# A change to a kernel

A Trainium2 kernel in Tile for eight cores. Each change is traced through the code before it is run; then its result is given, and at the end why.

## The inputs

From the reference program:

~~~python
D_MODEL = 2048
BATCH = 1
SEQ = 256
DEPTH = 2
N_MIXERS = 2
N_LAYERS_A = (DEPTH + N_MIXERS - 1) // N_MIXERS
N_LAYERS_B = DEPTH // N_MIXERS
CHUNK = 64
EPS = 1e-6
A_HEADS = 8
A_DV = D_MODEL // A_HEADS
A_DK = A_DV // 2
A_QK = A_HEADS * A_DK
A_V = A_HEADS * A_DV
A_IN = 2 * A_QK + 2 * A_V + 4 * A_HEADS
B_EXPAND = 128
B_HEADS = D_MODEL // B_EXPAND
B_DK = B_EXPAND
B_DV = D_MODEL // B_HEADS
B_F = B_HEADS * B_DK
B_V = B_HEADS * B_DV
B_IN = 3 * B_F + 2 * B_V
D_FF = 5504
CONV_W = 3
kernel_name = "hybrid_mlstm_hgrn2_convglu_encoder"
_drawn_inputs = setup_float32
def setup_float32(seed: int = 0) -> dict:
    key = jax.random.key(0)
    ks = jax.random.split(key, 20)
    f32 = jnp.float32
    nrm = lambda k, shape, scale: jax.random.normal(k, shape, f32) * scale
    i_bias = -3.0 + 0.1 * jax.random.normal(ks[0], (N_LAYERS_A, 2, A_HEADS), f32)
    f_bias = jnp.linspace(3.0, 6.0, A_HEADS, dtype=f32) + 0.1 * jax.random.normal(ks[1], (N_LAYERS_A, 2, A_HEADS), f32)
    b_gate = jnp.stack([i_bias[:, 0], f_bias[:, 0], i_bias[:, 1], f_bias[:, 1]], axis=1).reshape(N_LAYERS_A, 4 * A_HEADS)
    return {
        "x": jax.random.normal(ks[2], (BATCH, SEQ, D_MODEL), f32),
        "norm_mix_g": 1.0 + nrm(ks[3], (DEPTH, D_MODEL), 0.02),
        "norm_ffn_g": 1.0 + nrm(ks[4], (DEPTH, D_MODEL), 0.02),
        "mlstm_w_in": nrm(ks[5], (N_LAYERS_A, D_MODEL, A_IN), D_MODEL ** -0.5),
        "mlstm_b_gate": b_gate,
        "mlstm_head_g": 1.0 + nrm(ks[6], (N_LAYERS_A, A_V), 0.02),
        "mlstm_w_out": nrm(ks[7], (N_LAYERS_A, A_V, D_MODEL), A_V ** -0.5),
        "hgrn_w_in": nrm(ks[8], (N_LAYERS_B, D_MODEL, B_IN), D_MODEL ** -0.5),
        "hgrn_lb": nrm(ks[9], (DEPTH, B_F), 0.5),
        "hgrn_head_g": 1.0 + nrm(ks[10], (N_LAYERS_B, B_V), 0.02),
        "hgrn_w_out": nrm(ks[11], (N_LAYERS_B, B_V, D_MODEL), B_V ** -0.5),
        "ffn_w_up": nrm(ks[12], (DEPTH, D_MODEL, 2 * D_FF), D_MODEL ** -0.5),
        "ffn_conv_w": nrm(ks[13], (DEPTH, CONV_W, D_FF), CONV_W ** -0.5),
        "ffn_conv_b": nrm(ks[14], (DEPTH, D_FF), 0.02),
        "ffn_w_down": nrm(ks[15], (DEPTH, D_FF, D_MODEL), D_FF ** -0.5),
        "final_g": 1.0 + nrm(ks[16], (D_MODEL,), 0.02),
    }
def setup_float32(seed=0):
    import zlib
    import numpy as np
    out = dict(_drawn_inputs(seed))
    spreads = {}
    factors = {'mlstm_head_g': 3.77,
     'hgrn_head_g': 21.318,
     'ffn_conv_b': 3.556,
     'final_g': 8.444,
     'norm_ffn_g': 3.522}
    for name, (base, spread) in spreads.items():
        noise = np.random.default_rng([zlib.crc32(name.encode()), seed]).standard_normal(out[name].shape)
        drawn = base * np.exp(spread * noise) if base else spread * noise
        out[name] = __import__('jax').numpy.asarray(drawn.astype(out[name].dtype))
    for name, factor in factors.items():
        out[name] = (out[name] * factor).astype(out[name].dtype)
    return out
def setup_inputs():
    return {k: jnp.asarray(v).astype(jnp.bfloat16) for k, v in setup_float32(0).items()}
~~~

## The kernel

This version passes the check below. Parts that the changes do not touch are left out, as marked.

~~~python
import ml_dtypes
import numpy as np
import concourse.bass as bass
from concourse import mybir
ALL = ("core_a", "core_b", "hbm")
G8 = [list(range(8))]
BF = mybir.dt.bfloat16
F32 = mybir.dt.float32
U8 = mybir.dt.uint8
AF = mybir.ActivationFunctionType
ALU = mybir.AluOpType
AX = mybir.AxisListType
T = 256
D = 2048
FF = 688
EPS = 1e-6
HS_LEVELS = [128, 64, 32, 16, 8, 4, 2]
IN_PIECES = [[(0, 128), (128, 256)], [(0, 129), (129, 256)]]
OUT_PIECES = [[(0, 127), (127, 256)], [(0, 128), (128, 256)]]
def input_shard_spec():
    return {
        "norm_ffn_g": (None, ALL),
# ... lines 23 to 46 left out
    cb = np.concatenate([np.eye(128), np.eye(128)[::-1], pre, pre.T] + tmat[0] + tmat[1], axis=1).astype(ml_dtypes.bfloat16)
# ... lines 48 to 65 left out
class Arena:
    serial = 0
    def __init__(self, pool, base, size):
        self.pool, self.base, self.size = pool, base, size
        self.reset()
    def reset(self):
        self.used, self.slots = 0, {}
        Arena.serial += 1
        self.gen = Arena.serial
    def tile(self, shape, dt, name, tag=None, bufs=1):
        key = tag or name
        if key not in self.slots:
            n = 1
            for d in shape[1:]:
                n *= d
            n = (n * {BF: 2, F32: 4, U8: 1}[dt] + 31) // 32 * 32
            self.slots[key] = self.base + self.used
            self.used += n * bufs
            assert self.used <= self.size, (key, self.base, self.used, self.size)
        return self.pool.tile(
            list(shape), dt, name=name, tag=f"{key}_{self.base}_{self.gen}", bufs=bufs, offset=self.slots[key]
        )
def kernel(tc, ins, outs):
    nc = tc.nc
    cb_np, cf_np, um_np = _constants()
    cb_d = nc.inline_tensor(cb_np, name="cb_d")
    cf_d = nc.inline_tensor(cf_np, name="cf_d")
    um_d = nc.inline_tensor(um_np, name="um_d")
    V, S, P, TE, SP = nc.vector, nc.scalar, nc.gpsimd, nc.tensor, nc.sync
    with tc.sbuf_pool(name="sb", bufs=1) as pool, tc.psum_pool(name="ps", bufs=8) as pp:
# ... lines 96 to 105 left out
        def ps(shape=(128, 512), dt=F32):
            return pp.tile(list(shape), dt, name="ps", tag="ps")
        def view(t, off, dims):
            a = t[:]
            return bass.AP(a.tensor, a.offset + off, [list(a.ap[0])] + [list(d) for d in dims])
        def gate(dma, inst):
            tc.add_manual_dep(
                dma.ins,
                inst.ins.name,
                mybir.DependencyInfo(mybir.DependencyClass.Sync, mybir.DependencyReason.DATA),
                reason="load order",
            )
# ... lines 118 to 121 left out
        vr = wp.tile([80, 128], BF, name="vr")
        V.memset(vr[:], 0.0)
        bg = wp.tile([128, 32], BF, name="bg")
# ... lines 125 to 128 left out
        for l in range(2):
            P.dma_start(vr[32 + 15 * l : 47 + 15 * l, :], ins["ffn_conv_w"][l, :, 0:640].rearrange("j (r p) -> j r p", p=128))
        P.dma_start(vr[62:68, 0:48], ins["ffn_conv_w"][:, :, 640:688].rearrange("l j p -> (l j) p"))
        P.dma_start(vr[68:78, :], ins["ffn_conv_b"][:, 0:640].rearrange("l (r p) -> l r p", p=128))
        P.dma_start(vr[78:80, 0:48], ins["ffn_conv_b"][:, 640:688])
        P.dma_start(vr[28:32, :], ins["hgrn_lb"].rearrange("l (r p) -> l r p", p=128))
        P.dma_start(vr[22:24, :], row(ins["final_g"][:], 2))
        P.dma_start(vr[26:28, :], row(ins["hgrn_head_g"][0], 2))
        xt = arenas["wdn"].tile([128, 2, D], BF, name="xt")
        for tt in range(2):
            SP.dma_start(xt[:, tt, :], ins["x"][0, tt * 128 : tt * 128 + 128, :])
        cb = wp.tile([128, 20 * 128], BF, name="cb")
        cf = wp.tile([128, 384 + 258], F32, name="cf")
        um = wp.tile([128, 6 * 256], U8, name="um")
        row = lambda a, n: a.rearrange("(r p) -> r p", p=128)
        vra = wp.tile([16, 128], BF, name="vra")
        SP.dma_start(cb[:, 0:512], cb_d[:, 0:512])
        SP.dma_start(vra[:], row(ins["norm_mix_g"][0], 16))
        pid = SP.partition_id()
        mw = ins["mlstm_w_in"][0].rearrange("(k p) c -> p k c", p=128)
        wvg = rA.tile([128, 16, 288], BF, name="wvg")
        wq = rA.tile([128, 16, 128], BF, name="wq")
        wk = rA.tile([128, 16, 128], BF, name="wk")
        wo = rA.tile([128, 16, 256], BF, name="wo")
        SP.dma_start(wvg[:, :, 256:288], mw[:, :, 6144:6176])
        for kg in range(4):
            k = slice(4 * kg, 4 * kg + 4)
            SP.dma_start(wvg[:, k, 0:256], mw[:, k, bass.ds(2048 + pid * 256, 256)])
        SP.dma_start(wq[:], mw[:, :, bass.ds(pid * 128, 128)])
        SP.dma_start(cf[:], cf_d[:, :])
        SP.dma_start(wk[:], mw[:, :, bass.ds(1024 + pid * 128, 128)])
        for kg in range(2):
            k = slice(8 * kg, 8 * kg + 8)
            SP.dma_start(wo[:, k, :], mw[:, k, bass.ds(4096 + pid * 256, 256)])
        xo = ph.tile([128, 2, 256], BF, name="xo")
        SP.dma_start(xo[:], ins["x"][0, :, bass.ds(pid * 256, 256)].rearrange("(t p) c -> p t c", p=128))
        SP.dma_start(vr[20:22, :], row(ins["norm_mix_g"][1, bass.ds(pid * 256, 256)], 2))
        def load_wout(src, after=None):
            t = arenas["wout"].tile([128, 16, 256], BF, name="wout")
            for kg in range(2):
                k = slice(8 * kg, 8 * kg + 8)
                d = SP.dma_start(t[:, k, :], src.rearrange("(k p) c -> p k c", p=128)[:, k, :])
                if after is not None:
                    gate(d, after)
            return t
        def new_up():
            arenas["wup"].reset()
            t = arenas["wup"].tile([128, 16, 2 * FF], BF, name="wup")
            rem = arenas["wup"].tile([128, 16, 112], BF, name="wrem")
            V.memset(rem[:, :, 48:64], 0.0)
            return t, rem
        def copy_remainders(up):
            t, rem = up
            for half in range(2):
                V.tensor_copy(rem[:, :, half * 64 : half * 64 + 48], t[:, :, half * FF + 640 : half * FF + 688])
        def load_up(t, l, half, kgs=range(4), after=None):
            src = ins["ffn_w_up"][l].rearrange("(k p) c -> p k c", p=128)
            for kg in kgs:
                k = slice(4 * kg, 4 * kg + 4)
                d = SP.dma_start(t[0][:, k, half * FF : half * FF + FF], src[:, k, bass.ds(half * 5504 + pid * FF, FF)])
                if after is not None:
                    gate(d, after)
        def load_down(l, after=None):
            arenas["wdn"].reset()
            t = arenas["wdn"].tile([128, 5, D], BF, name="wdn")
            src = ins["ffn_w_down"][l]
            for m in range(6):
                d = SP.dma_start(t[:, m, :] if m < 5 else wdr[0:48, :], src[m * 128 : min(m * 128 + 128, FF), :])
                if after is not None:
                    gate(d, after)
            return t
# ... lines 200 to 205 left out
        onesb = wp.tile([128, 1], BF, name="onesb")
        V.memset(onesb[:], 1.0)
        onesm = wp.tile([128, 128], BF, name="onesm")
        V.memset(onesm[:], 1.0)
        onesf = wp.tile([128, 256], F32, name="onesf")
        V.memset(onesf[:], 1.0)
        epst = wp.tile([128, 1], F32, name="epst")
        V.memset(epst[:], EPS)
        mhalf = wp.tile([128, 2], F32, name="mhalf")
        V.memset(mhalf[:], -0.5)
        gz = com.tile([128, 2, 2, 2, 2, 2], BF, name="gz")
        V.memset(gz[:], 0.0)
        gT = com.tile([128, 6, T], BF, name="gT")
        V.memset(gT[:, 5, :], 0.0)
        wdr = wp.tile([128, D], BF, name="wdr")
        V.memset(wdr[:], 0.0)
        asb = com.tile([128, 6, 258], BF, name="asb")
        V.memset(asb[:], 0.0)
        v1 = ph.tile([128, 2, 258], BF, name="v1")
        V.memset(v1[:, :, 256:258], 1.0)
        wps = ps()
        for _ in range(36):
            TE.matmul(wps[:, 0:128], onesm[:], onesm[:], start=True, stop=True)
        ga = wp.tile([128, 16], F32, name="ga")
        ga_ps = ps((128, 1024), BF)
        ssq0 = ph.tile([128, 2], F32, name="ssq0")
        junk = arenas["wdn"].tile([128, D], BF, name="junk")
        rs0 = ph.tile([128, 2], F32, name="rs0")
        hn0 = rA.tile([128, 16, T], BF, name="hn0")
        pts = [ps((128, 1024), BF) for _ in range(4)]
        for tt in range(2):
# ... lines 237 to 242 left out
        for tt in range(2):
# ... lines 244 to 252 left out
        vec = wp.tile([128, 80], F32, name="vec")
        col = lambda c, n=1: vec[:, c : c + n]
        hg = wp.tile([128, 4], F32, name="hg")
        lb = wp.tile([128, 2], F32, name="lb")
        oml2 = wp.tile([128, 2], F32, name="oml2")
        omln2 = wp.tile([128, 2], F32, name="omln2")
        lbp = wp.tile([128, 2], F32, name="lbp")
        def small_vectors():
            vt_ps = ps((128, 1024), BF)
            TE.transpose(vt_ps[:, 0:80], vr[:], idb[0:80, 0:80])
            V.tensor_copy(vec[:], vt_ps[:, 0:80])
            V.tensor_scalar(hg[:], col(24, 4), 0.5, None, ALU.mult)
        def lower_bounds():
            V.tensor_tensor(lb[:], col(30, 2), col(28, 2), ALU.subtract)
            S.activation(lb[:], lb[:], AF.Tanh, scale=0.5)
            V.tensor_scalar(lb[:], lb[:], 0.5, 0.5, ALU.mult, ALU.add)
            V.tensor_scalar(oml2[:], lb[:], -0.5, 0.5, ALU.mult, ALU.add)
            V.tensor_scalar(omln2[:], lb[:], 0.5, -0.5, ALU.mult, ALU.add)
            V.tensor_scalar(lbp[:], lb[:], 0.5, 0.5, ALU.mult, ALU.add)
        hT = com.tile([128, 2, T], F32, name="hT")
        def own_residual():
            pt = ps((128, 1024), BF)
            for ft in range(2):
                for tt in range(2):
                    o = ft * 256 + tt * 128
                    TE.transpose(pt[:, o : o + 128], xo[:, tt, ft * 128 : ft * 128 + 128], idb)
            V.tensor_copy(hT[:].rearrange("p f t -> p (f t)"), pt[:, 0:512])
        wout_m = load_wout(ins["mlstm_w_out"][0])
        wup0 = new_up()
        load_up(wup0, 0, 1)
        def warm(n):
            wps = ps()
            for _ in range(n):
                TE.matmul(wps[:, 0:256], onesm[:], cb[:, 0:256], start=True, stop=True)
        def gather(name, src, n, stream):
            w = (n + 15) // 16 * 16
            buf = com.tile([128, 8, 264], BF, name="xch", tag="xch" + stream, bufs=2)
            dst = buf[:, :, 0:n]
            with tc.collective(replica_groups=G8, shared_outs=[dst], sems=1, stream=stream) as cc:
                inc = cc.remote_dma_broadcast_einops(dst, src, remote_sem=cc.sems[0], repeat="R p f -> S p R f")
                cc.wait_inc(cc.sems[0], inc, acquire=[dst])
            return buf
        def alltoall(name, src, n, stream):
            buf = com.tile([128, 8, 264], BF, name="xch", tag="xch" + stream, bufs=2)
            dst = buf[:, :, 0:n]
            with tc.collective(replica_groups=G8, shared_outs=[dst], sems=1, stream=stream) as cc:
                inc = cc.remote_dma_broadcast_einops(dst, src, remote_sem=cc.sems[0], rearrange="R p S f -> S p R f")
                cc.wait_inc(cc.sems[0], inc, acquire=[dst])
            return buf
        def send_h(lo, hi, gcol, stream):
            n = hi - lo
            n0, n1 = min(n, 128), n - 128
            pay = com.tile([128, 264], BF, name="pay", tag="pay" + stream, bufs=2)
            sq = com.tile([128, 2, 130], BF, name="sq", tag="sq" + stream, bufs=2)
            S.activation(sq[:, :, 0:n], hT[:, :, lo:hi], AF.Square)
            sv = pay[:, 2 * n : 2 * n + 4]
            V.memset(sv, 0.0)
            V.tensor_scalar(pay[:, 0:n], hT[:, 0, lo:hi], col(gcol), None, ALU.mult)
            V.tensor_scalar(pay[:, n : 2 * n], hT[:, 1, lo:hi], col(gcol + 1), None, ALU.mult)
            def finish():
                sp_ = ps()
                for ft in range(2):
                    TE.matmul(sp_[0:n0, 0:1], sq[:, ft, 0:n0], onesb[:], start=ft == 0, stop=ft == 1)
                if n1 > 0:
                    for ft in range(2):
                        TE.matmul(sp_[0:n1, 1:2], sq[:, ft, 128:n], onesb[:], start=ft == 0, stop=ft == 1)
                last = None
                for c in range(2 if n1 > 0 else 1):
                    m = n1 if c else n0
                    V.tensor_copy(sv[0:m, 2 * c : 2 * c + 1], sp_[0:m, c : c + 1])
                    last = V.tensor_tensor(
                        sv[0:m, 2 * c + 1 : 2 * c + 2], sp_[0:m, c : c + 1], sv[0:m, 2 * c : 2 * c + 1], ALU.subtract
                    )
                return gather("h", pay[:, 0 : 2 * n + 4], 2 * n + 4, stream), last
            return finish
        arrived = {}
        def token_rstd(buf, n, stream):
            rs = com.tile([128, 2], F32, name="rs", tag="rs" + stream, bufs=2)
            sv = buf[:, :, 2 * n : 2 * n + 4].rearrange("p r (c a) -> p c r a", a=2)
            arrived["h" + stream] = V.tensor_reduce(rs[:], sv, AX.XY, ALU.add)
            V.tensor_scalar(rs[:], rs[:], 1.0 / D, EPS, ALU.mult, ALU.add)
            P.tensor_tensor(rs[:], rs[:], mhalf[:], ALU.pow)
            return rs
        def row_rstd(buf, lo, hi, rbc, stream):
            n = hi - lo
            rs = token_rstd(buf, n, stream)
            dg = com.tile([128, 128], F32, name="dg", tag="dg" + stream, bufs=1)
            n0 = min(n, 128)
            V.tensor_scalar(dg[:], idf, rs[:, 0:1], None, ALU.mult)
            bp = ps()
            TE.matmul(bp[:, 0:n0], onesf[0:n0, 0:128], dg[0:n0, 0:n0], start=True, stop=True)
            if n > 128:
                TE.matmul(bp[:, 128:n], onesf[0 : n - 128, 0:128], rs[0 : n - 128, 1:2], start=True, stop=True)
            S.copy(rbc[:, lo:hi], bp[:, 0:n])
        def out_proj(yall, wout, lo, hi):
            n = hi - lo
            def half(ft):
                op = ps()
                for k in range(16):
                    TE.matmul(
                        op[:, 0:n],
                        wout[:, k, ft * 128 : ft * 128 + 128],
                        yall[:, k // 2, (k % 2) * n : (k % 2) * n + n],
                        start=k == 0,
                        stop=k == 15,
                    )
                V.tensor_tensor(hT[:, ft, lo:hi], hT[:, ft, lo:hi], op[:, 0:n], ALU.add)
            return half
        def mixer_end(yall, wout, gcol, l):
            a, b = [out_proj(yall[j], wout, *IN_PIECES[l][j]) for j in range(2)]
            a(0)
            a(1)
            fa = send_h(*IN_PIECES[l][0], gcol, "A")
            b(0)
            ha, _ = fa()
            b(1)
            fb = send_h(*IN_PIECES[l][1], gcol, "B")
            hb, last = fb()
            warm(13)
            return [ha, hb], last
        def head_stats(num, nseg):
            w = 256 // nseg
            ss = com.tile([128, 2], F32, name="ss", tag="ss", bufs=2)
            jk = ph.tile([128, 256], BF, name="jk", tag="jk", bufs=2)
            for s in range(nseg):
                S.activation(jk[:, s * w : s * w + w], num[:, s * w : s * w + w], AF.Square, accum_out=ss[:, s : s + 1])
            P.tensor_scalar(ss[:, 0:nseg], ss[:, 0:nseg], 1.0 / w, EPS, ALU.mult, ALU.add)
            P.tensor_tensor(ss[:, 0:nseg], ss[:, 0:nseg], mhalf[:, 0:nseg], ALU.pow)
            return ss
        def head_scale(num, ss, nseg):
            w = 256 // nseg
            yn = ph.tile([128, 256], F32, name="yn", tag="yn", bufs=2)
            for s in range(nseg):
                o, i = yn[:, s * w : s * w + w], num[:, s * w : s * w + w]
                if s:
                    S.activation(o, i, AF.Copy, scale=ss[:, s : s + 1])
                else:
                    V.tensor_scalar(o, i, ss[:, s : s + 1], None, ALU.mult)
            return yn
        def head_send(yns, gate, l):
            yps = []
            for j in range(2):
                yp = ps()
                for vt in range(2):
                    TE.transpose(yp[:, vt * 128 : vt * 128 + 128], yns[j][:, vt * 128 : vt * 128 + 128], idf)
                yps.append(yp[:, 0:256].rearrange("p (v t) -> p v t", v=2))
            warm(13)
            out = []
            for p, (lo, hi) in enumerate(IN_PIECES[l]):
                yt = ph.tile([128, 2, 129], BF, name="yt", tag="yt", bufs=2)
                yv = yt[:].rearrange("p v t -> p (v t)")[:, 0 : 2 * (hi - lo)]
                yo = yv.rearrange("p (v t) -> p v t", v=2)
                for j in range(2):
                    a, b = max(lo, j * 128), min(hi, j * 128 + 128)
                    if a < b:
                        V.tensor_tensor(
                            yo[:, :, a - lo : b - lo], yps[j][:, :, a - j * 128 : b - j * 128], gate[:, :, a:b], ALU.mult
                        )
                out.append(gather("y", yv, 2 * (hi - lo), "AB"[p]))
            return out
        def log_sigmoid_parts(dst, src, tmp):
            S.activation(tmp, src, AF.Abs)
            S.activation(tmp, tmp, AF.Exp, scale=-1.0)
            S.activation(tmp, tmp, AF.Ln, bias=1.0)
            V.scalar_tensor_tensor(dst, src, 0.0, tmp, ALU.min, ALU.subtract)
# ... lines 418 to 426 left out
        g4 = ph.tile([128, 2, 4], F32, name="g4")
        mine = lambda a: a.rearrange("p (j h) -> p j h", j=4)[:, :, bass.ds(pidv, 1)]
        for tt in range(2):
# ... lines 430 to 432 left out
        lft = ph.tile([128, 2, 2], F32, name="lft")
        lfs = ph.tile([128, 2, 2], F32, name="lfs")
# ... lines 435 to 445 left out
        for tt in range(2):
# ... lines 447 to 454 left out
        u_t = ph.tile([128, 2, 2], F32, name="u_t")
# ... lines 456 to 461 left out
        rbc0 = ph.tile([128, T], F32, name="rbc0")
        dgs = []
        for tt in range(2):
            dg = com.tile([128, 128], F32, name="dg", tag="dg" + "AB"[tt])
# ... lines 466 to 478 left out
        Br = ph.tile([2, T], F32, name="Br")
        ur = ph.tile([2, T], F32, name="ur")
        Mr = ph.tile([2, T], F32, name="Mr")
        mr = ph.tile([2, T], F32, name="mr")
# ... lines 483 to 486 left out
        mrr = ph.tile([2, T], F32, name="mrr")
# ... lines 488 to 493 left out
        for tt in range(2):
            TE.matmul(prb[:, tt * 128 : tt * 128 + 128], onesf[:, 0:128], dgs[tt][:], start=True, stop=True)
        S.copy(rbc0[:], prb[:, 0:T])
        for tt in range(2):
# ... lines 498 to 503 left out
        for j in range(2):
            dt_ = ph.tile([128, 3, 128], F32, name="dt_", tag="dt_", bufs=2)
            for b, (d, i) in enumerate(blocks[j]):
# ... lines 507 to 510 left out
                else:
                    V.tensor_scalar(dt_[:, b, :], nm, u, 0.0, ALU.add, ALU.min)
            S.activation(dt_[:], dt_[:], AF.Exp)
            dts.append(dt_)
        qs = ph.tile([128, T], BF, name="qs")
        ks = ph.tile([128, T], BF, name="ks")
        V.scalar_tensor_tensor(qs[:], pq[:, 0:T], 128.0**-0.5, rbc0[:], ALU.mult, ALU.mult)
        V.tensor_tensor(ks[:], pk[:, 0:T], rbc0[:], ALU.mult)
        S.preload_act_table_set("gelu_and_others")
        oraw = rA.tile([128, 2, T], F32, name="oraw")
        gate_m = rA.tile([128, 2, T], F32, name="gate_m")
        pqk = ps()
        sTs = [None, None]
        def scores():
            for i in range(2):
                TE.matmul(pqk[:, i * 256 : i * 256 + 256], ks[:, i * 128 : i * 128 + 128], qs[:], start=True, stop=True)
            for j in range(2):
                sT = sTs[j] = ph.tile([128, 3, 128], BF, name="sT", tag="sT", bufs=2)
                for b, (d, i) in enumerate(blocks[j]):
                    o = i * 256 + j * 128
                    V.tensor_tensor(sT[:, b, :], dts[j][:, b, :], pqk[:, o : o + 128], ALU.mult)
        em_t = ph.tile([128, 2, 2], F32, name="em_t")
        def floors():
            ptm = ps()
            for d in range(2):
                for tt in range(2):
                    c = d * 2 + tt
                    TE.matmul(
                        ptm[:, c : c + 1], (mr, mrr)[d][:, tt * 128 : tt * 128 + 128], sel[0:2, 256 + d : 257 + d], start=True, stop=True
                    )
            V.tensor_scalar(em_t[:].rearrange("p d t -> p (d t)"), ptm[:, 0:4], -1.0, 85.0, ALU.mult, ALU.min)
            S.activation(em_t[:], em_t[:], AF.Exp)
        pns = [[None, None], [None, None]]
        def attend_m(j):
            for d in range(2):
                bl = [b for b in range(3) if blocks[j][b][0] == d]
                pn = pns[j][d] = ps()
                for n_, b in enumerate(bl):
                    TE.matmul(
                        pn[:, 0:257], sTs[j][:, b, :], v1[:, blocks[j][b][1], 0:257], start=n_ == 0, stop=n_ == len(bl) - 1
                    )
        stats = []
        ysums = []
        def divide():
            rr = ph.tile([128, 2, 2], F32, name="rr")
            ysums.extend(ph.tile([128, 256], F32, name=f"ysum{j}") for j in range(2))
            for j in range(2):
                for d in range(2):
                    S.activation(rr[:, d, j : j + 1], pns[j][d][:, 256:257], AF.Abs)
            V.tensor_tensor(rr[:], rr[:], em_t[:], ALU.max)
            V.reciprocal(rr[:], rr[:])
            for j in range(2):
                S.activation(ysums[j][:], pns[j][0][:, 0:256], AF.Copy, scale=rr[:, 0, j : j + 1])
                V.scalar_tensor_tensor(ysums[j][:], pns[j][1][:, 0:256], rr[:, 1, j : j + 1], ysums[j][:], ALU.mult, ALU.add)
            stats.extend(head_stats(ysums[j], 1) for j in range(2))
        def attend_all():
            attend_m(1)
            divide()
# ... lines 569 to 578 left out
        for vt in range(2):
            V.tensor_scalar(gate_m[:, vt, :], oraw[:, vt, :], 1.0, hg[:, vt : vt + 1], ALU.add, ALU.mult)
            yns.append(head_scale(ysums[vt], stats[vt], 1))
        warm(18)
        yall = head_send(yns, gate_m, 0)
        own_residual()
        lower_bounds()
        dve_guard.__exit__(None, None, None)
        hall, sent = mixer_end(yall, wout_m, 16, 0)
        def ffn(l, wup, wdn_box, hall, gcol, loads_at):
            up = wup
            wup, wrem = up
            rbc = com.tile([128, T], F32, name="rbc", tag="rbc", bufs=2)
            vsb = ph.tile([128, 6, T], BF, name="vsb", tag="vsb")
            def rhs(j, k):
                n = IN_PIECES[l][j][1] - IN_PIECES[l][j][0]
                return hall[j][:, k // 2, (k % 2) * n : (k % 2) * n + n]
            for j, (lo, hi) in enumerate(IN_PIECES[l]):
                for m in range(5):
                    pu = ps()
                    for k in range(16):
                        c0 = FF + m * 128
                        TE.matmul(pu[:, 0 : hi - lo], wup[:, k, c0 : c0 + 128], rhs(j, k), start=k == 0, stop=k == 15)
                    S.copy(vsb[:, m, lo:hi], pu[:, 0 : hi - lo])
                    if m == 2:
                        row_rstd(hall[j], lo, hi, rbc, "AB"[j])
                        if j == 1:
                            loads_at("hB")
            copy_remainders(up)
            wdn = wdn_box[0]
            behind = []
            for j, (lo, hi) in enumerate(IN_PIECES[l]):
# ... lines 611 to 613 left out
                for m in range(6):
# ... lines 615 to 622 left out
                    c1 = ph.tile([128, 130], F32, name="c1", tag="c1", bufs=3)
                    gl = ph.tile([128, 130], BF, name="gl", tag="gl", bufs=3)
                    def w(t_):
                        if t_ < 3:
                            c = 32 + (l * 3 + t_) * 5 + m if m < 5 else 62 + l * 3 + t_
                        else:
                            c = 68 + l * 5 + m if m < 5 else 78 + l
                        return vec[0:np_, c : c + 1]
# ... lines 631 to 636 left out
                    def glu(gl=gl, c=c, np_=np_, m=m, olo=olo, ohi=ohi):
                        S.activation(gl[0:np_, 0 : ohi - olo], c, AF.Gelu)
                        V.tensor_tensor(gT[0:np_, m, olo:ohi], gl[0:np_, 0 : ohi - olo], vsb[0:np_, m, olo:ohi], ALU.mult)
                    behind.append(glu)
            behind.pop()()
            def down(j, between={}):
                lo, hi = OUT_PIECES[l][j]
                n = hi - lo
                ys = ph.tile([128, 8, 258], BF, name="ys", tag="ys" + "AB"[j])
                for R in range(8):
                    pd = ps()
                    for ft in range(2):
                        f0 = (2 * R + ft) * 128
                        for k in range(6):
                            TE.matmul(
                                pd[:, ft * n : ft * n + n],
                                wdn[:, k, f0 : f0 + 128] if k < 5 else wdr[:, f0 : f0 + 128],
                                gT[:, k, lo:hi],
                                start=k == 0,
                                stop=k == 5,
                            )
                    last = (S.copy if R % 2 else V.tensor_copy)(ys[:, R, 0 : 2 * n], pd[:, 0 : 2 * n])
                    if R in between:
                        between[R]()
                return alltoall("rs", ys[:, :, 0 : 2 * n], 2 * n, "AB"[j]), last
            def reduce(rec, j):
                lo, hi = OUT_PIECES[l][j]
                n = hi - lo
                pr = ps()
                for R in range(8):
                    TE.matmul(pr[:, 0 : 2 * n], idb, rec[:, R, 0 : 2 * n], start=R == 0, stop=R == 7)
                red = ph.tile([128, 2, 130], F32, name="red", tag="red" + "AB"[j])
                for ft in range(2):
                    arrived["rs" + "AB"[j]] = V.tensor_tensor(red[:, ft, 0:n], pr[:, ft * n : ft * n + n], rbc[:, lo:hi], ALU.mult)
                V.tensor_tensor(hT[:, :, lo:hi], hT[:, :, lo:hi], red[:, :, 0:n], ALU.add)
                return send_h(lo, hi, gcol, "AB"[j])
            fins = {}
            recA, _ = down(0)
            def step_a():
                fins["A"] = reduce(recA, 0)
                loads_at("rsA")
            def step_a2():
                fins["hA"], _ = fins["A"]()
            recB, last = down(1, {3: step_a, 6: step_a2} if l == 0 else {3: step_a})
            if l:
                step_a2()
            ha = fins["hA"]
            warm(13)
            def step_b1():
                fins["B"] = reduce(recB, 1)
            return ha, step_b1, lambda: fins["B"]()
        hw = ins["hgrn_w_in"][0].rearrange("(k p) c -> p k c", p=128)
        rA.reset()
        whg = [rA.tile([128, 16, 256], BF, name=f"whg{j}") for j in range(5)]
        def load_hgrn(j, after=None):
            for kg in range(2):
                k = slice(8 * kg, 8 * kg + 8)
                d = SP.dma_start(whg[j][:, k, :], hw[:, k, bass.ds(j * 2048 + pid * 256, 256)])
                if after is not None:
                    gate(d, after)
        ph.reset()
        wdn_box = []
        def loads_at(point):
            if point == "hB":
                load_up(wup0, 0, 0, after=arrived["hB"])
                wdn_box.append(load_down(0))
                SP.dma_start(cb[:, 512:], cb_d[:, 512:])
                SP.dma_start(um[:], um_d[:, :])
                for j in (3, 4, 2):
                    load_hgrn(j)
        hA, b1, b2 = ffn(0, wup0, wdn_box, hall, 20, loads_at)
        ph.reset()
        rbc = com.tile([128, T], F32, name="rbc", tag="rbc", bufs=2)
        fsb = ph.tile([128, 2, 2, T], F32, name="fsb")
        QQ = ph.tile([128, 2, 2, T], BF, name="QQ")
        KK = ph.tile([128, 2, 2, T], BF, name="KK")
        vTt = ph.tile([128, 2, T], BF, name="vTt")
        graw = ph.tile([128, 2, T], F32, name="graw")
        hall = [hA, None]
        gth = ph.tile([128, 2, T], F32, name="gth")
        lgf = ph.tile([128, 2, 2, T], F32, name="lgf")
        fdec = ph.tile([128, 2, 2, T], BF, name="fdec")
# ... lines 719 to 732 left out
        def project(j, hooks):
            pend = []
            for n_, (g, h) in enumerate([(g, h) for g in (3, 4, 2, 0, 1) for h in range(2)]):
                pend.append(in_proj(j, g, h))
                if n_ == 1:
                    row_rstd(hall[j], *OUT_PIECES[0][j], rbc, "AB"[j])
                if n_:
                    while pend:
                        pend.pop(0)()
                if n_ in hooks:
                    hooks[n_]()
        def forget(j):
            lo, hi = OUT_PIECES[0][j]
            S.activation(fsb[:, :, :, lo:hi], fsb[:, :, :, lo:hi], AF.Tanh, scale=0.5)
            for h in range(2):
                (P if h else V).tensor_scalar(
                    KK[:, :, h, lo:hi], fsb[:, :, h, lo:hi], omln2[:, h : h + 1], oml2[:, h : h + 1], ALU.mult, ALU.add
                )
        def log_forget(j):
            lo, hi = OUT_PIECES[0][j]
            S.activation(gth[:, :, lo:hi], graw[:, :, lo:hi], AF.Tanh, scale=0.5)
            S.preload_act_table_set("natural_log_exp_and_others")
            for h in range(2):
                f = fsb[:, :, h, lo:hi]
                S.activation(lgf[:, :, h, lo:hi], f, AF.Ln, bias=lbp[:, h : h + 1], scale=oml2[:, h : h + 1])
                P.tensor_scalar(fdec[:, :, h, lo:hi], f, oml2[:, h : h + 1], lbp[:, h : h + 1], ALU.mult, ALU.add)
                P.tensor_scalar(gth[:, h, lo:hi], gth[:, h, lo:hi], hg[:, 2 + h : 3 + h], hg[:, 2 + h : 3 + h], ALU.mult, ALU.add)
            if j == 0:
                S.preload_act_table_set("gelu_and_others")
        def queries(j):
            lo, hi = OUT_PIECES[0][j]
            V.tensor_copy(QQ[:, 1, :, lo:hi], QQ[:, 0, :, lo:hi])
        def second_piece():
            hall[1], _ = b2()
        LH = ph.tile([128, 8, 128], BF, name="LH")
        LL = ph.tile([128, 8, 128], BF, name="LL")
        def split_logs():
            for d in range(2):
                pl = ps()
                for h in range(2):
                    for half in range(2):
                        c = h * 2 + half
                        TE.transpose(pl[:, c * 128 : c * 128 + 128], lgf[:, d, h, half * 128 : half * 128 + 128], idf)
                lh = LH[:, d * 4 : d * 4 + 4, :].rearrange("p a b -> p (a b)")
                S.copy(lh, pl[:])
                V.tensor_tensor(LL[:, d * 4 : d * 4 + 4, :].rearrange("p a b -> p (a b)"), pl[:], lh, ALU.subtract)
        def loads_a():
            for j in (0, 1):
                load_hgrn(j, after=arrived["hA"] if j == 0 else None)
            b1()
        def loads_b():
            weights["wout"] = load_wout(ins["hgrn_w_out"][0], after=arrived["hB"])
            weights["wup"] = new_up()
            load_up(weights["wup"], 1, 1)
            load_up(weights["wup"], 1, 0)
# ... lines 788 to 799 left out
        wout_h, wup1 = weights["wout"], weights["wup"]
        def values():
            pvt = ps((128, 1024), BF)
            for tt in range(2):
                for h in range(2):
                    c = tt * 2 + h
                    TE.transpose(pvt[:, c * 128 : c * 128 + 128], vTt[:, h, tt * 128 : tt * 128 + 128], idb)
            V.tensor_copy(vtk[:].rearrange("p a b c -> p (a b c)"), pvt[:, 0:512])
# ... lines 808 to 811 left out
        def decays(li):
            hs = levels[li]
            E = Es[hs] = rE.tile([128, 1024], BF, name="E", tag="E", bufs=4)
# ... lines 815 to 824 left out
        def weigh(li):
# ... lines 826 to 828 left out
            W = Ws[hs] = rB.tile([128, 1024], BF, name="W", tag="W", bufs=4)
# ... lines 830 to 892 left out
        AT = rB.tile([128, 8, 128], BF, name="AT")
        Gc = rB.tile([128, 256], BF, name="Gc")
        vtk = rB.tile([128, 2, 2, 128], BF, name="vtk")
        gate_h = rB.tile([128, 2, T], F32, name="gate_h")
        pyg = rB.tile([128, 2, T], F32, name="pyg")
        AT128 = ph.tile([128, 4, 128], BF, name="AT128")
# ... lines 899 to 903 left out
        for li, hs in enumerate(levels):
# ... lines 905 to 908 left out
            if ahead and hs > 1:
                decays(ahead.pop(0))
        warm(4)
        for i in range(4):
            (S.copy if i == 1 else V.tensor_copy)(
                AT[i * 32 : i * 32 + 32, :, i * 32 : i * 32 + 32],
                Gc[i * 32 : i * 32 + 32, :].rearrange("p (c t) -> p c t", c=8),
            )
        py = ps()
        for j in range(2):
            for h in range(2):
                o = py[:, h * 256 + j * 128 : h * 256 + j * 128 + 128]
                d = 0 if j == 1 else 1
                TE.matmul(o, vtk[:, 1 - j, h, :], AT128[:, d * 2 + h, :], start=True, stop=False)
                TE.matmul(o, vtk[:, j, h, :], AT[:, h * 2 + j, :], start=False, stop=False)
                TE.matmul(o, vtk[:, j, h, :], AT[:, 4 + h * 2 + j, :], start=False, stop=True)
        pyv = py[:].rearrange("p (h t) -> p h t", h=2)
        sqy = ph.tile([128, 2, T], BF, name="sqy", tag="LH")
        rsy = ph.tile([128, 2, T], F32, name="rsy", tag="lgf")
        pss = [ps(), ps()]
        for p, (lo, hi) in enumerate(IN_PIECES[1]):
            S.activation(sqy[:, :, lo:hi], pyv[:, :, lo:hi], AF.Square)
            V.tensor_tensor(pyg[:, :, lo:hi], pyv[:, :, lo:hi], gate_h[:, :, lo:hi], ALU.mult)
        yall = []
        for p, (lo, hi) in enumerate(IN_PIECES[1]):
            n = hi - lo
            sv = pss[p][:, 0 : 2 * n].rearrange("p (h t) -> p h t", h=2)
            TE.matmul(sv, onesm[:], sqy[:, :, lo:hi], start=True, stop=True)
            S.activation(rsy[:, :, lo:hi], sv, AF.Ln, bias=epst[:], scale=1.0 / 128)
            S.activation(rsy[:, :, lo:hi], rsy[:, :, lo:hi], AF.Exp, scale=-0.5)
            yt = ph.tile([128, 2, 129], BF, name="yt", tag="yt", bufs=2)
            yv = yt[:].rearrange("p v t -> p (v t)")[:, 0 : 2 * n]
            V.tensor_tensor(yv.rearrange("p (v t) -> p v t", v=2), pyg[:, :, lo:hi], rsy[:, :, lo:hi], ALU.mult)
            yall.append(gather("y", yv, 2 * n, "AB"[p]))
        S.preload_act_table_set("gelu_and_others")
        warm(22)
        hall, _ = mixer_end(yall, wout_h, 18, 1)
        ph.reset()
        wdn_box = []
        def loads_at1(point):
            if point == "hB":
                wdn_box.append(load_down(1, after=arrived["hB"]))
        hA, b1, b2 = ffn(1, wup1, wdn_box, hall, 22, loads_at1)
        rA.reset()
        def finish(j, buf):
            lo, hi = OUT_PIECES[1][j]
            n = hi - lo
            rs = token_rstd(buf, n, "AB"[j])
            ob = rA.tile([128, D], BF, name="ob", tag="ob", bufs=2)
            for q, (c0, c1) in enumerate(((0, 1024), (1024, 1792), (1792, 2048))):
                pt = ps((128, 1024), BF)
                for m in range(c0 // 128, c1 // 128):
                    TE.transpose(pt[:, m * 128 - c0 : m * 128 - c0 + 128], buf[:, m // 2, (m % 2) * n : (m % 2) * n + n], idb)
                o = ob[:, c0:c1]
                if q == 1:
                    S.activation(o, pt[:, 0 : c1 - c0], AF.Copy, scale=rs[:, 0:1])
                else:
                    V.tensor_scalar(o, pt[:, 0 : c1 - c0], rs[:, 0:1], None, ALU.mult)
                if q == 0:
                    SP.dma_start(outs[0][0, lo:hi, 0:1024], ob[:, 0:1024])
            S.dma_start(outs[0][0, lo:hi, 1024:2048], ob[:, 1024:2048])
        warm(10)
        b1()
        finish(0, hA)
        hB, _ = b2()
        warm(18)
        finish(1, hB)
        order_guard.__exit__(None, None, None)
~~~

## The check

Each version is built for the chip and then run in the instruction-level simulator with its race detector on. The run must end, and the outputs must be finite and agree with the reference within bounds. A version can fail by a data race, a semaphore race, a deadlock, NaN or inf, wrong values, a read of memory that it has not written, or a refusal by the build. The simulator fills memory that was never written with NaN and refuses most reads of bytes that still belong to an earlier tile. Tile gives a tile its slot at its first write; tiles of one tag take their slots in the order in which the code first writes them, while other ready work may be reordered; a deadlock over slots is found when the kernel is built.

## Change 1, to the kernel above

~~~diff
--- before.py
+++ after.py
@@ -135,15 +135,15 @@
         P.dma_start(vr[22:24, :], row(ins["final_g"][:], 2))
         P.dma_start(vr[26:28, :], row(ins["hgrn_head_g"][0], 2))
         xt = arenas["wdn"].tile([128, 2, D], BF, name="xt")
-        for tt in range(2):
-            SP.dma_start(xt[:, tt, :], ins["x"][0, tt * 128 : tt * 128 + 128, :])
         cb = wp.tile([128, 20 * 128], BF, name="cb")
         cf = wp.tile([128, 384 + 258], F32, name="cf")
         um = wp.tile([128, 6 * 256], U8, name="um")
         row = lambda a, n: a.rearrange("(r p) -> r p", p=128)
         vra = wp.tile([16, 128], BF, name="vra")
-        SP.dma_start(cb[:, 0:512], cb_d[:, 0:512])
+        SP.dma_start(cb[:, 0:128], cb_d[:, 0:128])
         SP.dma_start(vra[:], row(ins["norm_mix_g"][0], 16))
+        for tt in range(2):
+            SP.dma_start(xt[:, tt, :], ins["x"][0, tt * 128 : tt * 128 + 128, :])
         pid = SP.partition_id()
         mw = ins["mlstm_w_in"][0].rearrange("(k p) c -> p k c", p=128)
         wvg = rA.tile([128, 16, 288], BF, name="wvg")
@@ -155,6 +155,7 @@
             k = slice(4 * kg, 4 * kg + 4)
             SP.dma_start(wvg[:, k, 0:256], mw[:, k, bass.ds(2048 + pid * 256, 256)])
         SP.dma_start(wq[:], mw[:, :, bass.ds(pid * 128, 128)])
+        SP.dma_start(cb[:, 128:512], cb_d[:, 128:512])
         SP.dma_start(cf[:], cf_d[:, :])
         SP.dma_start(wk[:], mw[:, :, bass.ds(1024 + pid * 128, 128)])
         for kg in range(2):
@@ -180,7 +181,7 @@
         def copy_remainders(up):
             t, rem = up
             for half in range(2):
-                V.tensor_copy(rem[:, :, half * 64 : half * 64 + 48], t[:, :, half * FF + 640 : half * FF + 688])
+                S.copy(rem[:, :, half * 64 : half * 64 + 48], t[:, :, half * FF + 640 : half * FF + 688])
         def load_up(t, l, half, kgs=range(4), after=None):
             src = ins["ffn_w_up"][l].rearrange("(k p) c -> p k c", p=128)
             for kg in kgs:
@@ -304,11 +305,11 @@
             n0, n1 = min(n, 128), n - 128
             pay = com.tile([128, 264], BF, name="pay", tag="pay" + stream, bufs=2)
             sq = com.tile([128, 2, 130], BF, name="sq", tag="sq" + stream, bufs=2)
-            S.activation(sq[:, :, 0:n], hT[:, :, lo:hi], AF.Square)
-            sv = pay[:, 2 * n : 2 * n + 4]
-            V.memset(sv, 0.0)
-            V.tensor_scalar(pay[:, 0:n], hT[:, 0, lo:hi], col(gcol), None, ALU.mult)
-            V.tensor_scalar(pay[:, n : 2 * n], hT[:, 1, lo:hi], col(gcol + 1), None, ALU.mult)
+            sv = pay[:, 2 * n : 2 * n + 4].bitcast(F32)
+            V.memset(pay[:, 2 * n : 2 * n + 4], 0.0)
+            def part(ft):
+                S.activation(sq[:, ft, 0:n], hT[:, ft, lo:hi], AF.Square)
+                V.tensor_scalar(pay[:, ft * n : ft * n + n], hT[:, ft, lo:hi], col(gcol + ft), None, ALU.mult)
             def finish():
                 sp_ = ps()
                 for ft in range(2):
@@ -316,22 +317,22 @@
                 if n1 > 0:
                     for ft in range(2):
                         TE.matmul(sp_[0:n1, 1:2], sq[:, ft, 128:n], onesb[:], start=ft == 0, stop=ft == 1)
-                last = None
-                for c in range(2 if n1 > 0 else 1):
-                    m = n1 if c else n0
-                    V.tensor_copy(sv[0:m, 2 * c : 2 * c + 1], sp_[0:m, c : c + 1])
-                    last = V.tensor_tensor(
-                        sv[0:m, 2 * c + 1 : 2 * c + 2], sp_[0:m, c : c + 1], sv[0:m, 2 * c : 2 * c + 1], ALU.subtract
-                    )
-                return gather("h", pay[:, 0 : 2 * n + 4], 2 * n + 4, stream), last
-            return finish
+                V.tensor_copy(sv[0:n0, 0:1], sp_[0:n0, 0:1])
+                if n1 > 0:
+                    V.tensor_copy(sv[0:n1, 1:2], sp_[0:n1, 1:2])
+                return gather("h", pay[:, 0 : 2 * n + 4], 2 * n + 4, stream)
+            return part, finish
         arrived = {}
-        def token_rstd(buf, n, stream):
+        def token_rstd(buf, n, stream, on_act=False):
             rs = com.tile([128, 2], F32, name="rs", tag="rs" + stream, bufs=2)
-            sv = buf[:, :, 2 * n : 2 * n + 4].rearrange("p r (c a) -> p c r a", a=2)
-            arrived["h" + stream] = V.tensor_reduce(rs[:], sv, AX.XY, ALU.add)
-            V.tensor_scalar(rs[:], rs[:], 1.0 / D, EPS, ALU.mult, ALU.add)
-            P.tensor_tensor(rs[:], rs[:], mhalf[:], ALU.pow)
+            sv = buf[:, :, 2 * n : 2 * n + 4].bitcast(F32).rearrange("p r c -> p c r")
+            arrived["h" + stream] = V.tensor_reduce(rs[:], sv, AX.X, ALU.add)
+            if on_act:
+                S.activation(rs[:], rs[:], AF.Ln, scale=1.0 / D, bias=epst[:])
+                S.activation(rs[:], rs[:], AF.Exp, scale=-0.5)
+            else:
+                V.tensor_scalar(rs[:], rs[:], 1.0 / D, EPS, ALU.mult, ALU.add)
+                P.tensor_tensor(rs[:], rs[:], mhalf[:], ALU.pow)
             return rs
         def row_rstd(buf, lo, hi, rbc, stream):
             n = hi - lo
@@ -344,7 +345,7 @@
             if n > 128:
                 TE.matmul(bp[:, 128:n], onesf[0 : n - 128, 0:128], rs[0 : n - 128, 1:2], start=True, stop=True)
             S.copy(rbc[:, lo:hi], bp[:, 0:n])
-        def out_proj(yall, wout, lo, hi):
+        def out_proj(yall, wout, lo, hi, part):
             n = hi - lo
             def half(ft):
                 op = ps()
@@ -357,19 +358,19 @@
                         stop=k == 15,
                     )
                 V.tensor_tensor(hT[:, ft, lo:hi], hT[:, ft, lo:hi], op[:, 0:n], ALU.add)
+                part(ft)
             return half
         def mixer_end(yall, wout, gcol, l):
-            a, b = [out_proj(yall[j], wout, *IN_PIECES[l][j]) for j in range(2)]
+            (pa, fa), (pb, fb) = [send_h(*IN_PIECES[l][j], gcol, "AB"[j]) for j in range(2)]
+            a, b = [out_proj(yall[j], wout, *IN_PIECES[l][j], (pa, pb)[j]) for j in range(2)]
             a(0)
             a(1)
-            fa = send_h(*IN_PIECES[l][0], gcol, "A")
             b(0)
-            ha, _ = fa()
+            ha = fa()
             b(1)
-            fb = send_h(*IN_PIECES[l][1], gcol, "B")
-            hb, last = fb()
-            warm(13)
-            return [ha, hb], last
+            hb = fb()
+            warm(6)
+            return [ha, hb]
         def head_stats(num, nseg):
             w = 256 // nseg
             ss = com.tile([128, 2], F32, name="ss", tag="ss", bufs=2)
@@ -516,7 +517,7 @@
         ks = ph.tile([128, T], BF, name="ks")
         V.scalar_tensor_tensor(qs[:], pq[:, 0:T], 128.0**-0.5, rbc0[:], ALU.mult, ALU.mult)
         V.tensor_tensor(ks[:], pk[:, 0:T], rbc0[:], ALU.mult)
-        S.preload_act_table_set("gelu_and_others")
+        S.preload_act_table_set("exp_and_others")
         oraw = rA.tile([128, 2, T], F32, name="oraw")
         gate_m = rA.tile([128, 2, T], F32, name="gate_m")
         pqk = ps()
@@ -583,8 +584,9 @@
         yall = head_send(yns, gate_m, 0)
         own_residual()
         lower_bounds()
+        S.preload_act_table_set("gelu_and_others")
         dve_guard.__exit__(None, None, None)
-        hall, sent = mixer_end(yall, wout_m, 16, 0)
+        hall = mixer_end(yall, wout_m, 16, 0)
         def ffn(l, wup, wdn_box, hall, gcol, loads_at):
             up = wup
             wup, wrem = up
@@ -604,7 +606,8 @@
                         row_rstd(hall[j], lo, hi, rbc, "AB"[j])
                         if j == 1:
                             loads_at("hB")
-            copy_remainders(up)
+                    if m == 4 and j == 1:
+                        copy_remainders(up)
             wdn = wdn_box[0]
             behind = []
             for j, (lo, hi) in enumerate(IN_PIECES[l]):
@@ -666,20 +669,20 @@
                 for R in range(8):
                     TE.matmul(pr[:, 0 : 2 * n], idb, rec[:, R, 0 : 2 * n], start=R == 0, stop=R == 7)
                 red = ph.tile([128, 2, 130], F32, name="red", tag="red" + "AB"[j])
+                part, finish = send_h(lo, hi, gcol, "AB"[j])
                 for ft in range(2):
                     arrived["rs" + "AB"[j]] = V.tensor_tensor(red[:, ft, 0:n], pr[:, ft * n : ft * n + n], rbc[:, lo:hi], ALU.mult)
-                V.tensor_tensor(hT[:, :, lo:hi], hT[:, :, lo:hi], red[:, :, 0:n], ALU.add)
-                return send_h(lo, hi, gcol, "AB"[j])
+                    V.tensor_tensor(hT[:, ft, lo:hi], hT[:, ft, lo:hi], red[:, ft, 0:n], ALU.add)
+                    part(ft)
+                return finish
             fins = {}
             recA, _ = down(0)
             def step_a():
                 fins["A"] = reduce(recA, 0)
                 loads_at("rsA")
             def step_a2():
-                fins["hA"], _ = fins["A"]()
-            recB, last = down(1, {3: step_a, 6: step_a2} if l == 0 else {3: step_a})
-            if l:
-                step_a2()
+                fins["hA"] = fins["A"]()
+            recB, last = down(1, {3: step_a, 4: step_a2})
             ha = fins["hA"]
             warm(13)
             def step_b1():
@@ -763,7 +766,7 @@
             lo, hi = OUT_PIECES[0][j]
             V.tensor_copy(QQ[:, 1, :, lo:hi], QQ[:, 0, :, lo:hi])
         def second_piece():
-            hall[1], _ = b2()
+            hall[1] = b2()
         LH = ph.tile([128, 8, 128], BF, name="LH")
         LL = ph.tile([128, 8, 128], BF, name="LL")
         def split_logs():
@@ -914,21 +917,28 @@
                 AT[i * 32 : i * 32 + 32, :, i * 32 : i * 32 + 32],
                 Gc[i * 32 : i * 32 + 32, :].rearrange("p (c t) -> p c t", c=8),
             )
-        py = ps()
-        for j in range(2):
-            for h in range(2):
-                o = py[:, h * 256 + j * 128 : h * 256 + j * 128 + 128]
+        pyv = []
+        for p, (lo, hi) in enumerate(IN_PIECES[1]):
+            py = ps()
+            n = hi - lo
+            for j in range(2):
+                a, b = max(lo, j * 128), min(hi, j * 128 + 128)
+                if a >= b:
+                    continue
+                c = slice(a - j * 128, b - j * 128)
                 d = 0 if j == 1 else 1
-                TE.matmul(o, vtk[:, 1 - j, h, :], AT128[:, d * 2 + h, :], start=True, stop=False)
-                TE.matmul(o, vtk[:, j, h, :], AT[:, h * 2 + j, :], start=False, stop=False)
-                TE.matmul(o, vtk[:, j, h, :], AT[:, 4 + h * 2 + j, :], start=False, stop=True)
-        pyv = py[:].rearrange("p (h t) -> p h t", h=2)
+                for h in range(2):
+                    o = py[:, h * n + a - lo : h * n + b - lo]
+                    TE.matmul(o, vtk[:, 1 - j, h, :], AT128[:, d * 2 + h, c], start=True, stop=False)
+                    TE.matmul(o, vtk[:, j, h, :], AT[:, h * 2 + j, c], start=False, stop=False)
+                    TE.matmul(o, vtk[:, j, h, :], AT[:, 4 + h * 2 + j, c], start=False, stop=True)
+            pyv.append(py[:, 0 : 2 * n].rearrange("p (h t) -> p h t", h=2))
         sqy = ph.tile([128, 2, T], BF, name="sqy", tag="LH")
         rsy = ph.tile([128, 2, T], F32, name="rsy", tag="lgf")
         pss = [ps(), ps()]
         for p, (lo, hi) in enumerate(IN_PIECES[1]):
-            S.activation(sqy[:, :, lo:hi], pyv[:, :, lo:hi], AF.Square)
-            V.tensor_tensor(pyg[:, :, lo:hi], pyv[:, :, lo:hi], gate_h[:, :, lo:hi], ALU.mult)
+            S.activation(sqy[:, :, lo:hi], pyv[p], AF.Square)
+            V.tensor_tensor(pyg[:, :, lo:hi], pyv[p], gate_h[:, :, lo:hi], ALU.mult)
         yall = []
         for p, (lo, hi) in enumerate(IN_PIECES[1]):
             n = hi - lo
@@ -941,8 +951,8 @@
             V.tensor_tensor(yv.rearrange("p (v t) -> p v t", v=2), pyg[:, :, lo:hi], rsy[:, :, lo:hi], ALU.mult)
             yall.append(gather("y", yv, 2 * n, "AB"[p]))
         S.preload_act_table_set("gelu_and_others")
-        warm(22)
-        hall, _ = mixer_end(yall, wout_h, 18, 1)
+        warm(16)
+        hall = mixer_end(yall, wout_h, 18, 1)
         ph.reset()
         wdn_box = []
         def loads_at1(point):
@@ -953,24 +963,22 @@
         def finish(j, buf):
             lo, hi = OUT_PIECES[1][j]
             n = hi - lo
-            rs = token_rstd(buf, n, "AB"[j])
+            rs = token_rstd(buf, n, "AB"[j], on_act=True)
             ob = rA.tile([128, D], BF, name="ob", tag="ob", bufs=2)
-            for q, (c0, c1) in enumerate(((0, 1024), (1024, 1792), (1792, 2048))):
+            for q, (c0, c1) in enumerate(((0, 640), (640, 1024), (1024, 1664), (1664, 2048))):
                 pt = ps((128, 1024), BF)
                 for m in range(c0 // 128, c1 // 128):
                     TE.transpose(pt[:, m * 128 - c0 : m * 128 - c0 + 128], buf[:, m // 2, (m % 2) * n : (m % 2) * n + n], idb)
                 o = ob[:, c0:c1]
-                if q == 1:
+                if q % 2:
                     S.activation(o, pt[:, 0 : c1 - c0], AF.Copy, scale=rs[:, 0:1])
+                    (S if q == 3 else SP).dma_start(outs[0][0, lo:hi, c1 - 1024 : c1], ob[:, c1 - 1024 : c1])
                 else:
                     V.tensor_scalar(o, pt[:, 0 : c1 - c0], rs[:, 0:1], None, ALU.mult)
-                if q == 0:
-                    SP.dma_start(outs[0][0, lo:hi, 0:1024], ob[:, 0:1024])
-            S.dma_start(outs[0][0, lo:hi, 1024:2048], ob[:, 1024:2048])
-        warm(10)
+        S.preload_act_table_set("natural_log_exp_and_others")
+        finish(0, hA)
         b1()
-        finish(0, hA)
-        hB, _ = b2()
+        hB = b2()
         warm(18)
         finish(1, hB)
         order_guard.__exit__(None, None, None)
~~~

### Trace

1. Hunks in diff order.
- The `xt` loads move behind `cb[:, 0:128]` and `vra`; `cb[:, 128:512]` becomes a separate later load.
- `copy_remainders` goes from V to S.
- `send_h`: `sv` becomes an fp32 view of four BF slots of `pay`. Squares and scaling go into `part(ft)`. `finish` copies the sums unsplit.
- `token_rstd`: fp32 reduce over X, and an optional Ln/Exp path.
- `out_proj` calls `part`; `mixer_end` builds both sends first and returns one list.
- Table preloads change to `exp_and_others`, then `gelu_and_others`.
- `copy_remainders` is called at `m == 4 and j == 1`.
- `reduce` works per `ft`; `step_a2` runs at R=4 for both layers.
- `py` becomes two PSUM tiles, one per piece.
- The final `finish` has four column groups and other DMAs, and `finish(0, hA)` runs before `b1()`.

2. Who writes `cb` before each read? `cb` columns 0:128 hold `np.eye(128)`, the BF identity. The early transposes need only that, `xt` and `vra`. Columns 128:512 hold the reversed eye and `pre`, `pre.T`; they load after `wq`. `warm` reads `cb[:, 0:256]` and is traced after both loads, so Tile makes it wait. Columns 512: come at `SP.dma_start(cb[:, 512:], ...)` as before. 128+384+2048=2560 covers the tile. The left-out transposes at 237-252 are not visible, but any reader of 128:512 traced there would follow the load in program order too, as all loads stand above it.

3. Is `S.copy` of the remainders legal, and has its source been written? It is SBUF to SBUF, BF, `[128,16,48]`, which ScalarE may do. Sources are columns 640:688 of each half. In layer 0, half 0 is loaded in `loads_at("hB")`, called at j=1, m=2; the new call is at j=1, m=4, later in the trace. `new_up` zeroed `rem[:, :, 48:64]`.
Can ACT hang behind it? The copy waits for `load_up(wup0, 0, 0, after=arrived["hB"])`, which waits for the V reduce of `row_rstd(hall[1])`. That reduce waits only for the gather. Nothing there waits for a later ACT instruction; `rbc`'s S.copy and the `vsb` copies of m = 0 to 4 stand before it. In layer 1 both halves were loaded in `loads_b`. No cycle.

4. Alignment and width of the fp32 view. The start is BF element 2n, byte 4n: for n=127, 508; n=128, 512; n=129, 516. All are multiples of 4, so the element-alignment rule of the Trainium skill (SBUF) holds. Four BF make two fp32. The largest piece needs 2·129+4=262 of 264 columns. In `buf` the R step is 264 BF = 132 fp32, a whole number, so the view of `[128,8,4]` becomes `[128,8,2]`.

5. Are all bytes of `pay` written before the gather? `V.memset(pay[:, 2 * n : 2 * n + 4], 0.0)` clears all 128 rows. `part(0)` and `part(1)` write 0:n and n:2n. `finish` writes rows 0:n0 of fp32 column 0, and rows 0:n1 of column 1. For n=127, n1=-1: row 127 of column 0 and all of column 1 stay zero. For n=129, n1=1: one row. Both parts run before `finish`: in `mixer_end` `a(0)`, `a(1)` precede `fa()`, and `b(0)`, `b(1)` precede `fb()`; in `reduce` the ft loop ends before `finish` is returned.

6. Does `part` see the updated residual? In `half(ft)` the V add into `hT[:, ft, lo:hi]` precedes `part(ft)`; `reduce` likewise adds before `part(ft)`. The early `send_h` calls only memset `pay`, under distinct tags payA and payB. `sq` is first written inside `part(0)`, and `sq[:, 0:2]` is complete before the matmuls.

7. Are fp32 bits safe inside a BF payload? The gather's source and destination are both BF, so the transfer needs no cast. A low half-word of an fp32 sum can have the bits 0x7F80 to 0x7FFF, a NaN or inf if read as BF. Every arithmetic reader takes the fp32 view: `buf[:, :, 2 * n : 2 * n + 4].bitcast(F32)`. The matmuls read only `(k % 2) * n` up to 2n. So no arithmetic meets those halves as BF. Whether a finiteness test looks at a DMA's elements is not settled by the printed lines; the Trainium skill does not say. This remains a residual doubt, not a finding.

8. Reduction shape: `"p r c -> p c r"` gives `[128,2,8]`; reduce over X gives `[128,2]`, as `rs`. Column 0 holds tokens 0:128 and column 1 token 128, which is what `row_rstd` reads in `rs[:, 0:1]` and `rs[0 : n - 128, 1:2]`. The earlier hi+lo sum equals the fp32 value within rounding.

9. ACT path: Ln(rs/D + EPS) with `epst[:]`, `[128,1]` fp32, then Exp(-0.5·). With zero column 1 this is Ln(1e-6), finite; and only `rs[:, 0:1]` is used. The preload `natural_log_exp_and_others` has both functions per the Trainium skill (ScalarE). The last Gelu of `ffn` is traced earlier; `b1` needs Square, which is in every set as filler or gets a load. The changed preload near `qs` precedes Exp and Tanh, both in `exp_and_others`; Gelu follows the later preload.

10. Two `py` tiles, `IN_PIECES[1]` = (0,129),(129,256).
- p=0, n=129. j=0: a,b=0,128, c=0:128; outputs 0:128 (h=0), 129:257 (h=1). j=1: a,b=128,129, c=0:1; outputs 128:129 and 257:258.
- p=1, n=127. j=0: a=129, b=128, skipped. j=1: c=1:128; outputs 0:127 and 127:254.
All of 0:258 and 0:254 are written.
Does a `start=True` hurt a neighbouring group? It clears bits of the whole bank, not data (Trainium skill, PSUM). Each three-matmul group ends before the next starts, so no open sum loses its bits. `pyv[p]` is `[128,2,n]`, matching `sqy[:, :, lo:hi]`; only one PSUM input goes to the V multiply. 258 fp32 is below 512.

11. `step_a2` at R=4. At R=3, `step_a` uses `pr`, then at R=4 `sp_`; each is read by V soon after, so of 8 slots none is held while waiting for a later write. The stream A order stays alltoall "rs", then gather "h"; B's alltoall follows. `recA` and `hA` take xchA slots in the same order as before. The older `hall[0]` is last read in the up projection, before `down(0)`.

12. Final `finish`. n=128 for both pieces. Groups of 5, 3, 5, 3 blocks; pt offsets reach 640 of 1024. q=1 sends 0:1024, after q=0 and q=1 wrote it; q=3 sends 1024:2048. All output columns are written once. `finish(0, hA)` before `b1()`: TE waits for `hA`, which peers send at their R=4, independent of stream B. No cycle.

13. Removed returns: `last` of the gathers and `sent` have no printed reader; `second_piece` and `hB = b2()` were adapted. The left-out parts of `ffn` and `in_proj` are not guessed at.

14. Weighing: no fault came out of the trace. The riskiest new access is the fp32 view in the BF payload, closed by the matching `.bitcast(F32)` in `token_rstd`, aside from the doubt of step 7, which would be E. Next is the split `py`, closed by the column arithmetic of step 10. The forecast is a pass.

Verdict before the run: it passes the check (chance of passing: 77 in 100).

### Result

The version produced NaN or inf.

~~~text
concourse.bass_interp.WorkerFailure: Worker process crashed during simulation: 2 (exit code 1), 3 (exit code 1), 7 (exit code 1), 8 (exit code 1)
Worker 2 raised bass_rust.NonfiniteError: pay_650 has 1 nan elements, 0.0030048076923076925%
(The other workers' errors are in this exception's `raised`, and on stderr.)
~~~

## Trying a fix

Step 7 left this open: `pay_650` is the gather's BF source, and 1 of 128 x 260 elements is 0.0030048 percent, so n is 128 and a low fp32 half met the test as NaN. The `.bitcast(F32)` line is at fault; every BF slot must hold a finite BF value.

~~~diff
--- before.py
+++ after.py
@@ -306,5 +306,5 @@
             pay = com.tile([128, 264], BF, name="pay", tag="pay" + stream, bufs=2)
             sq = com.tile([128, 2, 130], BF, name="sq", tag="sq" + stream, bufs=2)
-            sv = pay[:, 2 * n : 2 * n + 4].bitcast(F32)
+            sv = pay[:, 2 * n : 2 * n + 4]
             V.memset(pay[:, 2 * n : 2 * n + 4], 0.0)
             def part(ft):
@@ -318,7 +318,10 @@
                     for ft in range(2):
                         TE.matmul(sp_[0:n1, 1:2], sq[:, ft, 128:n], onesb[:], start=ft == 0, stop=ft == 1)
-                V.tensor_copy(sv[0:n0, 0:1], sp_[0:n0, 0:1])
-                if n1 > 0:
-                    V.tensor_copy(sv[0:n1, 1:2], sp_[0:n1, 1:2])
+                for c in range(2 if n1 > 0 else 1):
+                    m = n1 if c else n0
+                    V.tensor_copy(sv[0:m, 2 * c : 2 * c + 1], sp_[0:m, c : c + 1])
+                    V.tensor_tensor(
+                        sv[0:m, 2 * c + 1 : 2 * c + 2], sp_[0:m, c : c + 1], sv[0:m, 2 * c : 2 * c + 1], ALU.subtract
+                    )
                 return gather("h", pay[:, 0 : 2 * n + 4], 2 * n + 4, stream)
             return part, finish
@@ -326,6 +329,6 @@
         def token_rstd(buf, n, stream, on_act=False):
             rs = com.tile([128, 2], F32, name="rs", tag="rs" + stream, bufs=2)
-            sv = buf[:, :, 2 * n : 2 * n + 4].bitcast(F32).rearrange("p r c -> p c r")
-            arrived["h" + stream] = V.tensor_reduce(rs[:], sv, AX.X, ALU.add)
+            sv = buf[:, :, 2 * n : 2 * n + 4].rearrange("p r (c a) -> p c r a", a=2)
+            arrived["h" + stream] = V.tensor_reduce(rs[:], sv, AX.XY, ALU.add)
             if on_act:
                 S.activation(rs[:], rs[:], AF.Ln, scale=1.0 / D, bias=epst[:])
~~~

Each sum travels as a rounded BF value and a BF remainder, both finite, and the reduce adds the pair over all eight senders. All "h" gathers pass through `send_h`, so no other place carries fp32 bits in BF. The payload keeps its 2n + 4 columns and no tile grows. The risk left is a later fault in the split `py`, the table loads or the final `finish`, which the stopped run may not have reached. Chance of passing: 87 in 100.

The patched version passed the check.

The run confirms that payloads with split sums get through the check; the patched version was not run on a chip. The patch cures the fault: every slot again holds a finite BF number. It gives up the unsplit sum, with one more Vector subtraction per column and the four-slot reduce over `AX.XY`. No hunk was tested alone.

## Why change 1 failed

The rule is read from the message, whose percentage fits the gather's 128 x 260 BF operand: the simulator tests a transfer's elements by the dtype of its operand, although no arithmetic reads them so. A low half-word whose eight exponent bits are all ones is a BF NaN or inf: 256 of 65536 patterns. Before the change each sum went out as a BF value and a BF remainder, both finite.

Only the simulator's check objects: on a chip a DMA without a cast moves bytes, and `token_rstd` reads them back as fp32.

The trace in hindsight. Step 7 reached the place and then let it go: it called the finiteness test of a transfer "a residual doubt, not a finding". The check's own list names "NaN or inf" as a failure apart from "wrong values", and the gather's operand `pay[:, 0 : 2 * n + 4]` is BF, so the doubt deserved a count.

Per core there are 4 rounds of 256 token sums, 1024 in all; over eight cores 8192, so at 1 in 256, if the low bits are near uniform, about 32 hits are expected. Had the test been taken to cover transfers, failure was close to certain, not a small risk.

Step 7 also gave only 0x7F80 to 0x7FFF; the negative patterns 0xFF80 to 0xFFFF count too, which doubles the rate. Step 14 ranked the right access as riskiest but closed it by the matching `.bitcast(F32)`, which guards the reader and not the transfer. The alignment of step 4 and the written bytes of step 5 hold, but neither bears on what a BF slot contains. The patched version leaves the rest of the change in place and passes.

To carry over. When a change stores fp32 words in a BF buffer that is then sent as BF, count how many low halves can read as BF NaN or inf, because this simulator tests the payload in the dtype of the view through which the transfer reads it, even if every reader takes it back as fp32.
